# A change to a kernel

A Trainium2 kernel in Tile. Each change is traced through the code before it is run; then its result is given, and at the end why.

## The inputs

From the reference program:

~~~python
D_MODEL = 2048
BATCH = 1
SEQ = 256
DEPTH = 1
HEAD_DIM = 128
SB_HEADS = 6
SB_BLOCK = 128
DIL_GROUPS = ((128, 1), (512, 4), (2048, 16))
DIL_HEADS_PER_GROUP = 2
DIL_HEADS = DIL_HEADS_PER_GROUP * len(DIL_GROUPS)
GLA_HEADS = 4
GLA_DK = 128
GLA_DV = 256
GLA_GATE_RANK = 16
GLA_GATE_TAU = 16.0
GLA_CHUNK = 64
N_BRANCH = 3
D_FF = -(-8 * D_MODEL // (3 * 256)) * 256
N_MOD = 6
EPS = 1e-6
SB_W = SB_HEADS * HEAD_DIM
DIL_W = DIL_HEADS * HEAD_DIM
DIL_OUT_W = DIL_HEADS_PER_GROUP * HEAD_DIM
GLA_QK_W = GLA_HEADS * GLA_DK
GLA_V_W = GLA_HEADS * GLA_DV
IN_SPLITS = (SB_W, SB_W, SB_W, DIL_W, DIL_W, DIL_W, GLA_QK_W, GLA_QK_W, GLA_V_W, GLA_V_W, GLA_GATE_RANK, N_BRANCH * D_MODEL)
IN_WIDTH = sum(IN_SPLITS)
kernel_name = "hybrid_sb_dilated_gla_adaln_block"
_drawn_inputs = setup_inputs
def setup_inputs(seed: int = 0) -> dict:
    key = jax.random.key(seed)
    ks = jax.random.split(key, 20)
    L, D = DEPTH, D_MODEL
    def normal(k, shape, scale):
        return jax.random.normal(k, shape, jnp.float32) * scale
    return {
        "x": normal(ks[0], (BATCH, SEQ, D), 1.0),
        "c": normal(ks[1], (BATCH, D), 1.0),
        "w_ada": normal(ks[2], (L, D, N_MOD * D), 0.5 * D ** -0.5),
        "b_ada": normal(ks[3], (L, N_MOD * D), 0.02),
        "norm1_gain": 1.0 + normal(ks[4], (L, D), 0.02),
        "norm2_gain": 1.0 + normal(ks[5], (L, D), 0.02),
        "w_in": normal(ks[6], (L, D, IN_WIDTH), D ** -0.5),
        "sb_q_gain": 1.0 + normal(ks[7], (L, HEAD_DIM), 0.02),
        "sb_k_gain": 1.0 + normal(ks[8], (L, HEAD_DIM), 0.02),
        "dil_q_gain": 1.0 + normal(ks[9], (L, HEAD_DIM), 0.02),
        "dil_k_gain": 1.0 + normal(ks[10], (L, HEAD_DIM), 0.02),
        "w_gla_a": normal(ks[11], (L, GLA_GATE_RANK, GLA_QK_W), GLA_GATE_RANK ** -0.5),
        "b_gla_a": normal(ks[12], (L, GLA_QK_W), 0.02),
        "gla_out_gain": 1.0 + normal(ks[13], (L, GLA_DV), 0.02),
        "w_br_sb": normal(ks[14], (L, SB_W, D), SB_W ** -0.5),
        "w_br_dil": normal(ks[15], (L, DIL_OUT_W, D), DIL_OUT_W ** -0.5),
        "w_br_gla": normal(ks[16], (L, GLA_V_W, D), GLA_V_W ** -0.5),
        "w_out": normal(ks[17], (L, D, D), D ** -0.5),
        "w_ffn_in": normal(ks[18], (L, D, 2 * D_FF), D ** -0.5),
        "w_ffn_out": normal(ks[19], (L, D_FF, D), D_FF ** -0.5),
    }
def setup_inputs(seed=0):
    import zlib
    import numpy as np
    out = dict(_drawn_inputs(seed))
    spreads = {}
    factors = {'norm1_gain': 8.0,
     'norm2_gain': 8.0,
     'sb_q_gain': 28.673,
     'sb_k_gain': 30.827,
     'dil_q_gain': 8.0,
     'dil_k_gain': 8.0,
     'w_gla_a': 2.965,
     'b_gla_a': 41.957,
     'gla_out_gain': 8.0}
    for name, (base, spread) in spreads.items():
        noise = np.random.default_rng([zlib.crc32(name.encode()), seed]).standard_normal(out[name].shape)
        drawn = base * np.exp(spread * noise) if base else spread * noise
        out[name] = __import__('jax').numpy.asarray(drawn.astype(out[name].dtype))
    for name, factor in factors.items():
        out[name] = (out[name] * factor).astype(out[name].dtype)
    return out
~~~

## The kernel

This version passes the check below. Parts that the changes do not touch are left out, as marked.

~~~python
from contextlib import ExitStack, contextmanager, nullcontext
import numpy as np
import concourse.bass as bass
import concourse.tile as tile
from concourse import mybir
from concourse.masks import make_identity
from concourse._compat import with_exitstack
F32 = mybir.dt.float32
F32R = mybir.dt.float32r
U8 = mybir.dt.uint8
AF = mybir.ActivationFunctionType
ALU = mybir.AluOpType
AX = mybir.AxisListType
P = 128
T = 256
NT = T // P
D = 2048
KC = D // P
DFF = 5632
NB = 512
EPS = 1e-6
COL_A = 7680
COL_G = 7696
BLK_G = COL_A // 512
N_SB = 6
N_DIL = 6
# ... lines 27 to 33 stand in the diff
WARM = (8, 2, 2, 2, 1, 2, 2, 4)
BADA = 58
RATE_FIRST, RATE_NEXT = 0.95, 0.9
BLOCKS_X, BLOCKS_Y, BLOCKS_Z = (1, 2, 3, 4), (5, 6, 7, 8), (9, 10, 11, 12, 0)
TWO = 3
VISITS = ((BLOCKS_Z, 1, 5, 5, 7), (BLOCKS_Y, 3, 7, 7, 9), (BLOCKS_X, 4, 9, 9, 11),
          (BLOCKS_Y, 7, 11, 11, 13), (BLOCKS_Z, 5, 10, 13, 16))
LAST = {b: (k0, KC) for bs, k0 in ((BLOCKS_X, 9), (BLOCKS_Y, 11), (BLOCKS_Z, 10)) for b in bs}
GLA_LEVELS = (1, 2, 4, 8, 16, 32, 64)
NFF = 11
N2_AT = (10, 11)
FAST = range(2, 11)
OUT_UNITS = (4, 5, 6, 3)
OUT_A = tuple((p, 0) for p in range(8)) + tuple(x for i in range(6) for x in ((8 + i, 1), (14 + i, 0))) + ((20, 0), (21, 0))
OUT_B = ((0, 0), (1, 0)) + tuple(x for a, b in zip((8, 9, 10, 11, 12, 13, 6, 7), (2, 3, 4, 5, 14, 15, 16, 17)) for x in ((a, 1), (b, 0)))
PAIRS = ((0, 0), (1, 0), (5, 1), (2, 0), (6, 1), (7, 1), (3, 0), (4, 0))
PAIRS_4 = ((0, 0), (1, 0), (4, 1), (5, 1), (2, 0), (6, 1), (7, 1), (3, 0))
GATE_PAIRS_2 = ((0, 0), (1, 0), (4, 1), (2, 0), (3, 0), (5, 1), (6, 0), (7, 0))
GATE_PAIRS_3 = ((0, 0), (1, 0), (4, 1), (2, 0), (5, 1), (3, 0), (6, 1), (7, 0))
FOUR = (2, 3, 5, 6, 8)
RANK = 16
ROW_N1, ROW_N2, ROW_SBQ, ROW_SBK, ROW_DILQ, ROW_DILK, ROW_GB, ROW_GG = 16, 32, 48, 49, 50, 51, 52, 56
def shape_constants():
    i = np.arange(P)
    low = (i[:, None] > i[None, :]).astype(np.float32)
    bias = np.where(i[:, None] < i[None, :], 0.0, -1e30).astype(np.float32)
# ... lines 60 to 63 left out
    for window, dil in ((128, 1), (512, 4), (2048, 16)):
        ok = (delta >= 0) & (delta % dil == 0) & (delta <= window)
        dist.append(np.where(ok, delta, 1e30).astype(np.float32))
    dist = np.stack(dist, axis=1)
    masks = []
    for lv in GLA_LEVELS:
        seg = (i[:, None] // (2 * lv)) == (i[None, :] // (2 * lv))
        masks.append(seg & ((i[:, None] // lv) % 2 == 0) & ((i[None, :] // lv) % 2 == 1))
    masks.append(i[:, None] == i[None, :])
    masks = np.stack(masks, axis=1).astype(np.float32)
    return {"k_low": low, "k_bias": bias, "k_dist": dist, "k_lvl": masks}
@with_exitstack
def trunk(ctx: ExitStack, tc: tile.TileContext, I, out):
# ... lines 77 to 79 left out
    wp = ctx.enter_context(tc.tile_pool(name="wp", bufs=4))
    sp = ctx.enter_context(tc.tile_pool(name="sp", bufs=3))
    away = ctx.enter_context(tc.tile_pool(name="away", bufs=1, space=bass.MemoryType.DRAM))
# ... lines 83 to 85 left out
    def nm(base):
        uid[0] += 1
        return f"{base}_{uid[0]}"
    def S(tag, shape, dtype=F32):
        return slot.tile(shape, dtype, tag=tag, name=nm(tag))
    def small(shape, dtype=F32, bufs=8):
        return sp.tile(shape, dtype, tag="tiny", name=nm("tiny"), bufs=bufs)
    def scr(shape, dtype=F32):
        return sp.tile(shape, dtype, tag="scr", name=nm("scr"))
    def acc_bank(shape=None):
        return psa.tile(shape or [P, NB], F32, tag="acc", name=nm("acc"))
    def misc_bank(shape):
        return psm.tile(shape, F32, tag="misc", name=nm("misc"))
    @contextmanager
    def prio(offset=AHEAD):
        with tc.high_priority(offset=offset):
            start = tc.cur_priority
            yield
            n = tc.cur_priority - start
        tc.cur_priority += n
    state = {"rate": 0.0}
    bg = []
    after = []
    later = []
    def tick(n):
        state["due"] = state.get("due", 0.0) + n
        while state["due"] >= 1.0:
            state["due"] -= 1.0
            for work in (bg, after):
                if work and next(work[0], "end") == "end":
                    work.pop(0)
    def flush():
# ... lines 118 to 123 stand in the diff
        parts = []
        step, w = 2, NB
        with prio() if ahead else nullcontext():
            for ka in range(k0, k1, step):
                n = min(step, k1 - ka)
                raw = raw_tile(state.get("load_raws", ()))
                state["load"] = nc.sync.dma_start(raw[:, :n, :], src[b, :, ka : ka + n, :])
                i = len(spare) - (k1 - ka)
                if i >= 0:
                    hi = S(spare[i], [P, step, w], F32R)
                    lo = S(spare[i + 1], [P, step, w], F32R)
                else:
                    hi = wp.tile([P, step, w], F32R, tag="whi", name=nm("whi"), bufs=4)
                    lo = wp.tile([P, step, w], F32R, tag="wlo", name=nm("wlo"), bufs=4)
                if i >= 0 and late is not None:
                    state["casts_after"] = late
                with tc.issue_after(state["casts_after"]) if "casts_after" in state else nullcontext():
                    state["cast"] = nc.scalar.copy(hi[:, :n, :], raw[:, :n, :])
                state["split"] = nc.vector.tensor_tensor(lo[:, :n, :], raw[:, :n, :], hi[:, :n, :].bitcast(F32), op=ALU.subtract)
                parts += [(hi[:, i, :], lo[:, i, :]) for i in range(n)]
        if late is not None:
            state.pop("casts_after", None)
# ... lines 146 to 150 left out
    def block(pss, act, src, k0, k1, b, base=0, w=None, tiles=range(NT), go_on=False, more=False, seeded=False,
              steps=None, pace=None):
        if w is None:
            w = load_weights(src, k0, k1, b)
        if pace is None:
            pace = 1.0 if tiles[-1] == NT - 1 else 0.0
        for k in range(k0, k1):
            if (k - k0) % 2 == 0:
                tick(state["rate"] * pace)
            if k - k0 == DEFER and later:
                with tc.issue_after(state["mm"].ins), prio():
                    later.pop()()
            if steps and k - k0 in steps:
                with tc.issue_after(state["mm"].ins), prio():
                    steps[k - k0]()
            wh, wl = w[k - k0]
            for t in tiles:
                h, l = act(base + k, t)
                mm3(pss[t], h, l, wh, wl, k == k0 and not go_on, k == k1 - 1 and not more, seeded)
# ... lines 170 to 179 left out
        return (S(tag, [P, 2, NB], F32R) for tag in tags)
    def load_pair(src, p, b0, b1, fast, tags):
        def raw_at(b):
            raw = raw_tile(state.get("more_raws", ()))
            nc.sync.dma_start(raw, src[b, :, 2 * p : 2 * p + 2, :])
            return raw
        def sub(dst, x, y):
            chain = state.get("chain")
            with tc.issue_after(chain.ins) if chain is not None else nullcontext():
                done = nc.vector.tensor_tensor(dst, x, y, op=ALU.subtract)
# ... lines 190 to 192 left out
        def split(src):
            n = src.shape[1]
# ... lines 195 to 198 left out
            else:
                hi = wp.tile([P, 2, NB], F32R, tag="whi", name=nm("whi"), bufs=4)
                lo = wp.tile([P, 2, NB], F32R, tag="wlo", name=nm("wlo"), bufs=4)
            nc.scalar.copy(hi[:, :n, :], src)
            state["split"] = sub(lo[:, :n, :], src, hi[:, :n, :].bitcast(F32))
            return [(hi[:, i, :], lo[:, i, :]) for i in range(n)]
        with prio():
            if not fast:
                return [split(raw_at(b0)), split(raw_at(b1))]
            r0, r1 = raw_at(b0), raw_at(b1)
            b11, b21 = split(r0)
# ... lines 210 to 212 left out
            (b22,) = split(r1[:, 1:2])
            sub(tb[:, 0], r1[:, 1], ta[:, 0])
            sub(tb[:, 1], r0[:, 1], tb[:, 0])
            t1, t3 = split(ta)
            t2, t4 = split(tb)
            return b11, b21, b22, t1, t3, t2, t4
    def fast_products(src, b0, b1, order, at, sums, own, other, tags, hooks={}, more=False, look=None):
        ws, splits = [], []
        def load(n):
            while len(ws) < min(n, len(order)):
                ws.append(load_pair(src, order[len(ws)][0], b0, b1, order[len(ws)][1], tags))
                splits.append(state["split"])
        soon = AHEAD if hooks or more else 2 * AHEAD
# ... lines 226 to 236 left out
        for n, (p, fast) in enumerate(order):
            if look:
                state["split"] = splits[min(n + 1, end - 1)]
# ... lines 240 to 244 left out
            if n == 1 and later:
                with tc.issue_after(state["mm"].ins), prio():
                    later.pop()()
# ... lines 248 to 251 left out
            if fast:
# ... lines 253 to 258 left out
                for dst, (h, l), (wh, wl) in zip((p1, o[0][0], o[1][0], p5, p7, p6, o[0][1]), lefts, w):
                    mm3(dst, h, l, wh, wl, n == first_fast and any(dst is x for x in shared), n == last_fast)
            else:
                for c in range(2):
                    for t in range(NT):
                        for k in range(2):
                            h, l = at(2 * p + k, t)
                            closed = n == end - 1 and not more or merged or (c, t) == (1, 1) and n == last_plain
# ... lines 267 to 281 left out
        nc.vector.tensor_tensor(lo, ps, hi.bitcast(F32), op=ALU.subtract)
# ... lines 283 to 296 left out
    def spread(v, quarters, tag, first=False):
# ... lines 298 to 304 left out
        def behind():
            return nullcontext() if first else tc.issue_after(state["mm"].ins)
# ... lines 307 to 311 left out
        for q, dst in enumerate(quarters):
# ... lines 313 to 322 left out
            else:
                state.setdefault("spreads", []).append((dst, ps))
    def rsqrt_parts(ss, inv_n, shape):
# ... lines 326 to 329 left out
        nc.scalar.activation(y, y, AF.Exp, scale=-0.5)
# ... lines 331 to 334 left out
    def rsqrt(ss, inv_n, shape):
# ... lines 336 to 339 left out
        nc.scalar.activation(y, y, AF.Exp, scale=-0.5)
# ... lines 341 to 347 left out
    HALF = D // 2
    def columns_of(name):
        return const.tile([P, 2, KC], F32, name=name)
    def load_column(raw, seg, j, half):
        o = (seg * KC + j) * P
        return state.get("ada_queue", nc.sync).dma_start(raw, I["ada_t"][o : o + P, half * HALF : (half + 1) * HALF])
    def column_mac(v, seg, j, half, raw):
        o = BADA + seg * KC + j
        part = v[:, 0, j : j + 1]
        return nc.vector.tensor_tensor_reduce(
            out=raw, in0=raw, in1=cB[:, half * HALF : (half + 1) * HALF], scale=1.0,
# ... lines 359 to 364 left out
    ADA_TAGS = ("T4", "T5", "OS0", "OS1", "OS2", "OD")
# ... lines 366 to 368 left out
    def in_order(engines=("PE", "Activation", "DVE")):
        traced = nc.cur_bb.bb.instructions
        n = len(traced)
        yield
        for i in traced[n:]:
            if i.engine.name in engines:
                if i.engine in queue:
                    tc.add_manual_dep(
                        i, queue[i.engine].name,
                        mybir.DependencyInfo(mybir.DependencyClass.NoSync, mybir.DependencyReason.DATA), reason="in_order",
                    )
                queue[i.engine] = i
    mod1 = {SEG_SHIFT1: columns_of("shift1"), SEG_SCALE1: columns_of("scale1")}
    def gains(k):
        return (mod1[seg][:, 1, k : k + 1] for seg in (SEG_SHIFT1, SEG_SCALE1))
    def chunk_macs(k, raws):
        for seg, raw in zip((SEG_SCALE1, SEG_SHIFT1), (raws[:2], raws[2:])):
            for half in range(2):
# ... lines 387 to 392 stand in the diff
            if k % 4 == 0:
                with tc.issue_after(state["split"].ins if "split" in state else queue[mybir.EngineType.DVE]):
                    normed(state["root"], k, k + 4)
            for seg in (SEG_SCALE1, SEG_SHIFT1):
                for half in range(2):
                    with prio():
                        raw = S(ADA_TAGS[count % len(ADA_TAGS)], [P, HALF])
                        load_column(raw, seg, k, half)
                        with tc.issue_after(queue[mybir.EngineType.DVE]):
                            column_mac(mod1[seg], seg, k, half, raw)
                    count += 1
# ... lines 404 to 411 stand in the diff
        return S(ring["tags"][ring["n"] % len(ring["tags"])], shape, dtype)
    macs = []
    def mac():
        v, seg, j, half, raw, done = macs.pop(0)
        with tc.issue_after(state["split"].ins):
            column_mac(v, seg, j, half, raw)
        if done is not None:
            after.append(done)
    def ada_segment_steps(v, seg, done):
        for j in range(KC):
            for half in range(2):
                while len(macs) >= len(ring["tags"]) - ring.get("spare", len(ring["tags"]) > 3):
                    mac()
                raw = araw([P, HALF])
                with prio(), tc.issue_after(state["loads_after"]) if "loads_after" in state else nullcontext():
                    load_column(raw, seg, j, half)
                macs.append((v, seg, j, half, raw, done if (j, half) == (KC - 1, 1) else None))
# ... lines 429 to 434 left out
    def silu_of_c():
        c = vec[:, :KC]
        turned = small([P, KC])
        nc.scalar.activation(turned, c, AF.Exp, scale=-1.0)
# ... lines 439 to 452 left out
    def root_of(sums):
        act = nc.scalar.activation
        v, y, z, r = (x for x in S("X0", [P, 4, T]).rearrange("p a t -> a p t"))
        first = xT[0][:, 0, :]
        act(y, sums, AF.Ln, bias=eps_c[:, 0:1], scale=1.0 / D)
        nc.vector.tensor_scalar(v, sums, 1.0 / D, EPS, op0=ALU.mult, op1=ALU.add)
        act(y, y, AF.Exp, scale=-0.5)
        act(z, y, AF.Square)
        nc.vector.tensor_tensor(first, first, y, op=ALU.mult)
        nc.vector.tensor_mul(z, z, v)
        nc.vector.tensor_scalar(z, z, -0.5, 1.5, op0=ALU.mult, op1=ALU.add)
        nc.vector.tensor_tensor(first, first, z, op=ALU.mult)
        nc.vector.tensor_mul(r, y, z)
        return r
    def normed(r, k0, k1):
        x = xT[k0 // 4][:, k0 % 4 : (k1 - 1) % 4 + 1]
        nc.vector.tensor_tensor(x, x, r.unsqueeze(1).to_broadcast([P, k1 - k0, T]), op=ALU.mult)
    def keep_warm(n):
        ps = acc_bank()
        for _ in range(n):
            nc.tensor.matmul(ps, ones_r, wide, start=True, stop=True)
# ... lines 474 to 485 stand in the diff
            nc.scalar.activation(hf, src, AF.Identity, bias=sh, scale=sc)
        nc.vector.tensor_tensor(hT[1][k // 4][:, k % 4, :], hf, hi.bitcast(F32), op=ALU.subtract)
    def h_at(k, t):
        c = slice(t * P, (t + 1) * P)
        return hT[0][k // 4][:, k % 4, c], hT[1][k // 4][:, k % 4, c]
    w_in = I["w_in"]
    A = [None] * 13
    carried = []
    def proj_block(k0, k1, b, w=None, carry=False, steps=None, bank=acc_bank):
        go_on = bool(carried)
        pss = carried.pop() if go_on else [bank([P, NB]) for _ in range(NT)]
        seeded = A[b] is not None and not go_on
        if seeded:
            with prio():
                for t in range(NT):
                    nc.scalar.copy(pss[t], A[b][:, t, :])
        block(pss, h_at, w_in, k0, k1, b, w=w, go_on=go_on or seeded, more=carry, seeded=seeded or go_on, steps=steps)
        if carry:
            carried.append(pss)
            return
        evict(b, pss)
    def evict(b, pss):
        with prio():
            if A[b] is None:
                A[b] = S(f"A{b}", [P, NT, NB])
            for t in range(NT):
                nc.scalar.copy(A[b][:, t, :], pss[t])
    pending = []
    def seed(b, pss):
        with prio():
            for t in range(NT):
                nc.scalar.copy(pss[t], A[b][:, t, :])
    def visit(k0, k1, b, bank, carry):
        pss = [bank([P, NB]) for _ in range(NT)]
        seed(b, pss)
        w = load_weights(w_in, k0, k1, b)
# ... lines 522 to 527 stand in the diff
        rows = [S(tag, [P, 4, 2 * P] if i < 4 else [P, HALF]) for i, tag in enumerate(FIRST_TAGS)]
        raws, parts = {}, {}
        def load_mods(k, which):
            for i in which:
                load_column(rows[4 * k + i], (SEG_SCALE1, SEG_SHIFT1)[i // 2], k, i % 2)
        def raw_at(tag):
            return S(tag, [P, 2, NB]) if tag else wp.tile([P, 2, NB], F32, tag="raw", name=nm("raw"))
        def load_two(k, b, single=False, tag=None):
            raw = raws[k, b] = raw_at(tag)
            for n in range(2) if single else (slice(0, 2),):
                if single:
                    nc.sync.dma_start(raw[:, n, :], w_in[b + n, :, k, :])
                else:
                    nc.sync.dma_start(raw, w_in[b : b + 2, :, k, :].rearrange("b p c -> p b c"))
        def load_one(k, b, tag):
            raw = raws[k, b] = raw_at(tag)
            nc.sync.dma_start(raw[:, 0, :], w_in[b, :, k, :])
        def cast_one(k, b):
            hi = wp.tile([P, 2, NB], F32R, tag="whi", name=nm("whi"), bufs=4)
            lo = wp.tile([P, 2, NB], F32R, tag="wlo", name=nm("wlo"), bufs=4)
            nc.scalar.copy(hi[:, 0], raws[k, b][:, 0])
            parts[k, b] = hi[:, 0, :], lo[:, 0, :]
            parts[k, b, "lows"] = [
                lambda: nc.vector.tensor_tensor(lo[:, 0], raws[k, b][:, 0], hi[:, 0].bitcast(F32), op=ALU.subtract)
            ]
        def cast_two(k, b, single=False):
            hi = wp.tile([P, 2, NB], F32R, tag="whi", name=nm("whi"), bufs=4)
            lo = wp.tile([P, 2, NB], F32R, tag="wlo", name=nm("wlo"), bufs=4)
            for n in (0, 1) if single else (slice(0, 2),):
                nc.scalar.copy(hi[:, n], raws[k, b][:, n])
            for n in range(2):
                parts[k, b + n] = hi[:, n, :], lo[:, n, :]
            parts[k, b, "lows"] = [
                lambda n=n: nc.vector.tensor_tensor(lo[:, n], raws[k, b][:, n], hi[:, n].bitcast(F32), op=ALU.subtract)
                for n in ((0, 1) if single else (slice(0, 2),))
            ]
        def lows(k, b):
            parts[k, b, "lows"].pop(0)()
# ... lines 566 to 583 left out
        with in_order():
# ... lines 585 to 613 left out
            squares(0, "X1", sums)
            keep_warm(WARM[2])
            squares(1, "X2", sums)
            keep_warm(WARM[3])
            squares(2, "AR0", sums)
            on_pe(0)
            squares(3, "AR1", sums)
# ... lines 621 to 628 left out
            load_one(0, 0, "X1")
            load_mods(1, (2, 3))
            load_two(0, 5, tag="X2")
            load_two(0, 7, tag="AR0")
            load_two(1, 5, tag="AR1")
# ... lines 634 to 636 left out
            load_two(2, 5, tag="KD")
# ... lines 638 to 640 left out
            for i, seg in enumerate((SEG_SCALE1, SEG_SHIFT1)):
                col = slice(i * P, (i + 1) * P)
                nc.vector.tensor_tensor_reduce(
                    out=part[:, col], in0=mods[:, col], in1=ident if i else diag, scale=1.0,
# ... lines 645 to 648 left out
            make_h(0, True)
# ... lines 650 to 696 left out
            make_h(1)
# ... lines 698 to 703 left out
            for k in range(TWO):
                if k == 2:
                    cast_two(2, 5)
                    make_h(2)
                    lows(2, 5)
                    cast_two(2, 7)
                    lows(2, 7)
                for b in BLOCKS_Y:
                    start_block(b, k)
        pending.extend((b, banks[b]) for b in (5, 6, 8, 7))
        return load_two, cast_two, lows, parts
    def first_visit():
        held = {}
        for n, b in enumerate(BLOCKS_X):
            w = load_weights(w_in, 1, 3, b)
            evict(*pending.pop(0))
            held[b] = [(acc_bank, misc_bank)[n % 2]([P, NB]) for _ in range(NT)]
# ... lines 721 to 726 stand in the diff
                    load_two(3, b)
                    cast_two(3, b)
                    lows(3, b)
            block(held[b], h_at, w_in, 3, 4, b, w=[parts[3, b]], go_on=True, seeded=True)
            pending.append((b, held[b]))
            next(chunks)
    with prio(30000):
        load_two, cast_two, lows, parts = first_chunks()
    qg_sb = const.tile([P, 2], F32, name="qgains")
    rs = P**-0.5
    nc.vector.tensor_scalar(qg_sb[:, 0:1], vec[:, ROW_SBQ : ROW_SBQ + 1], rs, None, op0=ALU.mult)
# ... lines 738 to 744 stand in the diff
        visit(k0, k1, b, acc_bank if last or n % 2 == 0 else misc_bank, last)
        while steps < 4 * (until - TWO):
            next(chunks, None)
# ... lines 748 to 753 stand in the diff
    near, far = S("KD", [P, 2, 3 * P]), S("X0", [P, 3 * P])
    dist = [near[:, 0, :], near[:, 1, :], far]
    lvl = kc[:, 2:4, :].bitcast(U8).rearrange("p a (b c) -> p (a b) c", c=P)
    lvl_f = S("T4", [P, len(GLA_LEVELS) + 1, P])
    wga = kc[: 2 * RANK, 4:8, :].rearrange("p a b -> p (a b)")
    with prio():
        nc.sync.dma_start(low, I["k_low"])
        nc.sync.dma_start(bias, I["k_bias"])
        nc.sync.dma_start(lvl_f, I["k_lvl"])
        for i in range(2):
            nc.sync.dma_start(wga[i * RANK : (i + 1) * RANK, :], I["w_gla_a"])
    nc.scalar.copy(low_r, low)
    nc.gpsimd.tensor_copy(lvl, lvl_f)
    nc.sync.dma_start(near, I["k_dist"][:, 0:2, :])
    nc.sync.dma_start(far, I["k_dist"][:, 2, :])
    def head(c, t):
        return A[c // 4][:, t, (c % 4) * P : (c % 4 + 1) * P]
    def head2(c):
        return A[c // 4][:, :, (c % 4) * P : (c % 4 + 1) * P]
    def heads(b):
        return A[b].rearrange("p t (h d) -> p t h d", d=P)
    def qk_norm(parts):
        n = sum(h1 - h0 for _, h0, h1, _ in parts)
        ss = small([P, NT, n])
        places, o = [], 0
        for b, h0, h1, _ in parts:
            for t in range(NT):
                for h in range(h0, h1):
                    junk = scr([P, P])
                    i = o + h - h0
                    nc.scalar.activation(junk, heads(b)[:, t, h, :], AF.Square, accum_out=ss[:, t, i : i + 1])
            places.append(slice(o, o + h1 - h0))
            o += h1 - h0
        r = rsqrt(ss.rearrange("p t h -> p (t h)"), 1.0 / P, [P, NT * n])
        r = r.rearrange("p (t h) -> p t h", t=NT)
# ... lines 789 to 795 stand in the diff
        for b, h0, h1, gain in parts:
            for h in range(h0, h1, 2):
                ps = misc_bank([P, NT, 2, P])
                for t in range(NT):
                    for i in range(2):
                        with tc.issue_after(behind) if behind is not None else nullcontext():
                            nc.tensor.transpose(ps[:, t, i, :], heads(b)[:, t, h + i, :], ident)
                nc.scalar.activation(heads(b)[:, :, h : h + 2, :], ps, AF.Copy, scale=gain(h))
    W3 = 3 * P
    osb = None
    sb_q = lambda h: qg_sb[:, 0:1]
    sb_k = lambda h: vec[:, ROW_SBK : ROW_SBK + 1]
    sb_parts = ((0, 0, 4, sb_q), (1, 0, 4, lambda h: sb_q(h) if h < 2 else sb_k(h)), (2, 0, 4, sb_k))
    def stick_breaking():
        os_ = [S(f"OS{j}", [P, 2, 2, T], F32R) for j in range(3)]
        hi = [o[:, 0] for o in os_]
        lo = [o[:, 1] for o in os_]
        both = bias.unsqueeze(1).to_broadcast([P, 2, P])
        live = {}
        def scores(h):
# ... lines 816 to 824 left out
            nc.scalar.activation(soft, soft, AF.Exp, scale=-1.0)
            nc.scalar.activation(soft, soft, AF.Ln, bias=1.0)
# ... lines 827 to 851 left out
    def gla():
        hl = S("T6", [P, KC, 2, RANK], F32R)
        raw = wp.tile([P, KC, RANK], F32, tag="raw", name=nm("raw"))
        with prio():
            nc.sync.dma_start(raw, I["w_a"])
            hi, lo = hl[:, :, 0, :], hl[:, :, 1, :]
            nc.scalar.copy(hi, raw)
            nc.vector.tensor_tensor(lo, raw, hi.bitcast(F32), op=ALU.subtract)
# ... lines 860 to 870 left out
        for i, b in enumerate((9, 10, 11, 12)):
            steps = {1: lambda: sb_step(2 * i), 3: lambda: sb_step(2 * i + 1)}
            if i == 0:
                steps[2] = lambda: qk_turn(sb_parts[2:], state["mm"].ins)
            proj_block(*LAST[b], b, steps=steps)
        with tc.issue_after(state["mm"].ins), prio():
            sb_step(8)
        pre = S("T0", [P, N_GLA * T])
        suf = S("T1", [P, N_GLA * T])
        pv = pre.rearrange("p (h t) -> p h t", h=N_GLA)
        for h2 in range(2):
# ... lines 882 to 885 left out
            for i in range(2):
                h = 2 * h2 + i
                nc.scalar.activation(pv[:, h, :], ps[:, i, :], AF.Identity, bias=vec[:, ROW_GB + h : ROW_GB + h + 1])
        nc.scalar.activation(suf, pre, AF.Abs)
        nc.scalar.activation(suf, suf, AF.Exp, scale=-1.0)
        nc.scalar.activation(suf, suf, AF.Ln, bias=1.0)
# ... lines 892 to 894 left out
        for b, sc in ((9, rs), (10, 1.0)):
            banks = []
            for h2 in range(2):
# ... lines 898 to 901 left out
                banks.append(ps)
            v = A[b].rearrange("p a (b t) -> p (a b) t", t=T)
            for h2 in range(2):
                nc.scalar.activation(
                    v[:, 2 * h2 : 2 * h2 + 2, :], banks[h2].rearrange("p h t d -> p h (t d)"), AF.Copy, scale=sc
                )
            qk.append(A[b].rearrange("p a b -> p (a b)"))
# ... lines 909 to 940 left out
        for li, L in enumerate(GLA_LEVELS + (P,)):
# ... lines 942 to 944 left out
            nc.scalar.activation(fv[:, :, 0, :], sw[:, :, 0, :], AF.Exp, scale=1.0 / 16.0)
            nc.scalar.activation(fv[:, :, 1, :], pw[:, :, 1, :], AF.Exp, scale=1.0 / 16.0)
# ... lines 947 to 966 left out
        for t in range(NT):
# ... lines 968 to 978 left out
            og.append(o)
# ... lines 980 to 985 left out
    def dilated():
# ... lines 987 to 990 left out
        def scores(h0, h1):
            for h in range(h0, h1):
# ... lines 993 to 1003 left out
                for t, (a, b) in enumerate(spans):
                    nc.scalar.activation(
                        lg[:, a:b], lg[:, a:b], AF.Exp, bias=nmx[:, t : t + 1], accum_out=sm[:, t, h : h + 1]
# ... lines 1007 to 1034 left out
    def mixture(prob):
        oT = S("OD", [P, 2, 2, T], F32R)
        def turn(j):
            out = []
            for g in range(3):
# ... lines 1040 to 1044 left out
                out.append(pT)
# ... lines 1046 to 1054 left out
        def first():
            turned.append(turn(0))
        def second():
            products(0, turned[0])
            turned.append(turn(1))
        return oT, {6: first, 9: second, 12: lambda: products(1, turned[1])}
    mod2 = {}
    def columns(seg, v):
        if seg == SEG_SCALE2:
            scaled_gain(v, ROW_N2, 0, KC)
        mod2[seg] = v[:, 1, :]
        yield
    def rows_of(name, v, tags):
        rows = [S(tag, [P, 2 * NB]) for tag in tags]
        quarters = [a[:, c : c + NB] for a in rows for c in (0, NB)]
        yield from spread(v[:, 1, :], quarters, {"gate1": "T6", "gate2": "X0"}[name])
        state[name] = quarters
    def background():
        for seg in (SEG_SHIFT2, SEG_SCALE2, SEG_GATE1, SEG_GATE2):
            v = gate2_v if seg == SEG_GATE2 else columns_of(f"mod_{seg}")
            done = {SEG_GATE1: lambda: rows_of("gate1", v, ("T4", "T5")), SEG_GATE2: lambda: None}.get(seg, lambda: columns(seg, v))
# ... lines 1076 to 1081 stand in the diff
    state["rate"] = RATE_FIRST
    for b in range(0, 3):
        proj_block(*LAST[b], b)
    state["rate"] = 0.0
    qk_norm(sb_parts)
    proj_block(*LAST[3], 3)
    state["rate"] = RATE_IN
    proj_block(*LAST[4], 4)
    state["load_raws"] = ("X1", "X2")
    proj_block(*LAST[5], 5)
    qk_turn(sb_parts[:2], state["mm"].ins)
    sb_hi, sb_lo, sb_step = stick_breaking()
    og, og_norms = gla()
    state["rate"] = RATE_NEXT
    for b in range(6, 9):
        proj_block(*LAST[b], b)
    qk_norm(dil_parts)
    state["rate"] = RATE_MID
    ring["tags"] = ("AR0", "AR1", "KC", "OD")
    dil_scores, dil_weights = dilated()
    dil_steps = {
        7: lambda: qk_turn(dil_parts[:2], state["mm"].ins),
        10: lambda: qk_turn(dil_parts[2:], state["mm"].ins),
# ... lines 1105 to 1108 left out
    for j in range(2):
# ... lines 1110 to 1115 left out
        rr.append(r)
    gtags = (("A2", "A3", "A4"), ("A7", "A8", "T0"), ("X0", "X1", "X2"), ("A2", "A3", "A4"))
# ... lines 1118 to 1129 left out
    def gate_pair(br, order, own, other, rooms, raws=()):
        state["rate"] = RATE_PAIRS[br]
        state["more_rooms"], state["more_raws"] = rooms, raws
# ... lines 1133 to 1141 left out
    def sums_of_h(p0, n, scratch, tags):
        j, c = p0 // 2, slice(0, 2 * n)
        full = S(scratch[0], [P, 4, T])[:, c]
        with tc.issue_after(state["split"].ins):
            nc.vector.tensor_tensor(full, hT[0][j][:, c].bitcast(F32), hT[1][j][:, c].bitcast(F32), op=ALU.add)
        sf = S(scratch[1], [P, 4, 2, P])[:, :, :n]
        sums_of(sf, [full[:, :, t * P : (t + 1) * P] for t in range(NT)], slice(0, 2 * n, 2), slice(1, 2 * n, 2))
        if n == 2:
            hi, lo = (S(tag, [P, 4, n, P], F32R) for tag in tags)
        else:
            hl = S(tags[0], [P, 2, 4, n, P], F32R)
            hi, lo = hl[:, 0], hl[:, 1]
        nc.scalar.copy(hi, sf)
        state["split"] = nc.vector.tensor_tensor(lo, sf, hi.bitcast(F32), op=ALU.subtract)
        for m in range(n):
            h_sums[p0 + m] = [(hi[:, i, m, :], lo[:, i, m, :]) for i in range(4)]
    h_sums = {}
    with prio():
        groups = dil_weights()
        mixture_rows(*groups)
    state["rate"] = RATE_GATES
    gate_block(0, 0)
# ... lines 1164 to 1169 stand in the diff
    ogT = ([], [])
    for br in range(3):
        nc.scalar.activation(gates[0, br], gates[0, br], AF.Sigmoid)
    for j in range(2):
        sg = rr[j]
        with tc.issue_after(state["lse"].ins):
            nc.scalar.activation(sg, sg, AF.Silu)
        for t in range(NT):
            for h in (2 * j, 2 * j + 1):
                o, c = og[t][:, h, :], t * N_GLA + h
                with tc.issue_after(state["rows"].ins):
                    nc.vector.scalar_tensor_tensor(
                        o, o, og_norms[:, c : c + 1], sg[:, t, h % 2 * T : (h % 2 + 1) * T], op0=ALU.mult, op1=ALU.mult
                    )
    gtag = (("A11", "A12"), ("A5", "A6"))
    for j in range(2):
        hi = S(gtag[0][j], [P, 4, T], F32R)
        lo = S(gtag[1][j], [P, 4, T], F32R)
        for t in range(NT):
# ... lines 1189 to 1193 left out
            for par in range(2):
                gcol = vec[:, ROW_GG + par : ROW_GG + par + 1]
                src = ps[:, par:4:2, :]
                dh = hi[:, par:4:2, t * P : (t + 1) * P]
                dl = lo[:, par:4:2, t * P : (t + 1) * P]
                nc.scalar.activation(dh, src, AF.Copy, scale=gcol)
                nc.vector.scalar_tensor_tensor(dl, src, gcol, dh.bitcast(F32), op0=ALU.mult, op1=ALU.subtract)
        ogT[0].append(hi)
        ogT[1].append(lo)
# ... lines 1203 to 1213 left out
    def transpose_split(src, hi, lo, t, bank=misc_bank):
        ps = bank([P, 4, P])
        for i in range(4):
            nc.tensor.transpose(ps[:, i, :], src[:, i * P : (i + 1) * P], ident)
        c = slice(t * P, (t + 1) * P)
        split_from_psum(hi[:, :, c], lo[:, :, c], ps)
    def y_block(n, banks=(acc_bank, misc_bank, acc_bank)):
        y = S("T3", [P, NT, NB])
        for br, (src, kc, act) in enumerate(
            ((I["w_br_sb"], 6, sb_at), (I["w_br_dil"], 2, dil_at), (I["w_br_gla"], 8, gla_at))
        ):
            pss = [banks[br]([P, NB]) for _ in range(NT)]
            block(pss, act, src, 0, kc, n)
# ... lines 1227 to 1230 left out
                        nc.vector.tensor_mul(y[:, t, :], g, pss[t])
                    else:
                        nc.vector.tensor_mul(g, g, pss[t])
                        nc.vector.tensor_add(y[:, t, :], y[:, t, :], g)
        hi = S(ytags[n][0], [P, 4, T], F32R)
        lo = S(ytags[n][1], [P, 4, T], F32R)
        def turn():
            for t in range(NT):
                transpose_split(y[:, t, :], hi, lo, t)
        later.append(turn)
        yT.append((hi, lo))
    sums_of_h(4, 2, ("X1", "X2"), ("T1", "T2"))
    ring["tags"], ring["spare"] = ("AR0", "AR1", "KD"), 1
    state["raws"] = -1
    gate_pair(0, GATE_PAIRS_2, acc_bank, misc_bank, (("X1", "X2"), ("A9", "A10")), ("T0",))
    gate_pair(1, GATE_PAIRS_3, misc_bank, acc_bank, (("A9", "A10"), ("X1", "T0"), ("T4", "T5")), ("X2", "A8"))
    gate_pair(2, GATE_PAIRS_3, acc_bank, misc_bank, (("A9", "A10"), ("T4", "T5")), ("T0", "X2"))
# ... lines 1248 to 1254 stand in the diff
    X2_TAGS = ("A8", "A2", "A3", "A4")
    x2 = []
    def load_x2(n):
        xr = S(X2_TAGS[n], [P, NT, NB])
# ... lines 1259 to 1265 stand in the diff
        state["load_raws"] = ("T0", "A7", "X0", "X1", "X2")
    y_block(3)
    tc.keep_in_program_order(nc.scalar.preload_act_table_set("natural_log_exp_and_others"))
    def y_at(k, t):
        c = slice(t * P, (t + 1) * P)
        return yT[k // 4][0][:, k % 4, c], yT[k // 4][1][:, k % 4, c]
    while "gate1" not in state:
        tick(1)
    gate1 = state["gate1"]
    x2ss = const.tile([P, NT, 4], F32, name="x2ss")
    def residual(n, t, ps):
        xr = x2[n][:, t, :]
        tmp = scr([P, NB])
        nc.vector.tensor_mul(tmp, gate1[n], ps)
        nc.vector.tensor_add(xr, xr, tmp)
        junk = scr([P, NB])
        nc.scalar.activation(junk, xr, AF.Square, accum_out=x2ss[:, t, n : n + 1])
# ... lines 1283 to 1292 left out
    def norm2_turn(t, xs):
        c = slice(t * P, (t + 1) * P)
        banks = []
        for j in range(KC // 4):
# ... lines 1297 to 1299 left out
            banks.append(ps)
        for j, ps in enumerate(banks):
            hf = S(("OD", "T6")[j - 2], [P, 4, P]) if t == 0 and j >= 2 else scr([P, 4, P])
            h2_raw[j, t] = hf
            for i in range(4):
                k = 4 * j + i
                sh, sc = sh2[:, k : k + 1], sc2[:, k : k + 1]
                if j % 2:
                    nc.vector.tensor_scalar(hf[:, i, :], ps[:, i, :], sc, sh, op0=ALU.mult, op1=ALU.add)
                else:
                    nc.scalar.activation(hf[:, i, :], ps[:, i, :], AF.Identity, bias=sh, scale=sc)
            hi = h2[0][j][:, :, c]
            done = nc.scalar.copy(hi, hf)
            if (j, t) == (0, 0):
                state["late_casts"] = done.ins
            nc.vector.tensor_tensor(h2[1][j][:, :, c], hf, hi.bitcast(F32), op=ALU.subtract)
    h2_raw = {}
    x2_away = []
    def put_away(n):
        x2_away.append(away.tile([P, NT, NB], F32, tag=f"x2_{n}", name=nm("x2")))
        nc.gpsimd.dma_start(x2_away[n], x2[n])
    def bring_back(n, tag):
        x2[n] = S(tag, [P, NT, NB])
        nc.sync.dma_start(x2[n], x2_away[n])
    ring["tags"] = ("A12", "KD", "KC", "H7")
    for n in range(1, 4):
        load_x2(n)
    for n in range(3):
        state["rate"] = RATES_OP[n]
        pss = [acc_bank() for _ in range(NT)]
        block(pss, y_at, I["w_out"], 0, KC, n)
        with prio():
            for t in range(NT):
# ... lines 1333 to 1339 stand in the diff
    ring["tags"] = ("A12", "KD", "KC")
    while SEG_SCALE2 not in mod2:
        tick(1)
    sh2, sc2 = mod2[SEG_SHIFT2], mod2[SEG_SCALE2]
    h2 = ([S(f"H{j}", [P, 4, T], F32R) for j in range(4)], [S(f"H{4 + j}", [P, 4, T], F32R) for j in range(4)])
    for t in range(NT):
        ps = acc_bank()
        block({t: ps}, y_at, None, 0, KC, 0, w=w, tiles=(t,), steps={N2_AT[0]: lambda: norm2_turn(0, xs)} if t else None,
              pace=0)
        with prio(2 * AHEAD):
            residual(3, t, ps)
            xs = norm2_rows(t)
    put_away(3)
    def h2_at(k, t):
        c = slice(t * P, (t + 1) * P)
        return h2[0][k // 4][:, k % 4, c], h2[1][k // 4][:, k % 4, c]
    ftags = ["A0", "A1", "A5", "A6", "A7", "A9", "A10", "A11", "A12", "T0", "T1", "T2", "T3", "T4", "T5", "OS0",
             "ada", "ada", "AR1", "A4", "H0", "H1"]
    w_ff = I["w_ffn_in"]
    def sums_of_h2():
        out = {}
        for g, tags in ((3, ("OS1", "OS2")), (2, ("AR0", "X0"))):
            sf = S("AR1", [P, 4, 2, P])
            sums_of(sf, [h2_raw[g, t] for t in range(NT)], slice(0, 4, 2), slice(1, 4, 2))
            hi, lo = (S(tag, [P, 4, 2, P], F32R) for tag in tags)
            nc.scalar.copy(hi, sf)
            nc.vector.tensor_tensor(lo, sf, hi.bitcast(F32), op=ALU.subtract)
            for n in range(2):
                out[2 * g + n] = [(hi[:, j, n, :], lo[:, j, n, :]) for j in range(4)]
        return out
    MORE_ROOMS = ((("X1", "X2"), NFF), (("A2", "A3"), NFF), (("A4", "A8"), 10), (("T4", "T5"), 7))
    MORE_RAWS = (("AR1", 10), ("ada", 9))
    def rooms_until(i, rooms):
        return tuple(tags for tags, end in rooms if i < end)
    def fast_unit(i):
        own, other = (acc_bank, misc_bank) if i % 2 else (misc_bank, acc_bank)
# ... lines 1376 to 1381 stand in the diff
            flush()
        state["more_rooms"], state["more_raws"] = rooms_until(i, MORE_ROOMS), rooms_until(i, MORE_RAWS)
        if i in FAST:
            pg, pu = fast_unit(i)
        else:
            state["rate"] = RATES_FFN[2 * i]
            pg = [acc_bank() for _ in range(NT)]
        if i in FAST:
            pass
        elif i == 0:
            w = load_weights(w_ff, 0, KC, 0, spare=("A9", "A10", "A0", "A1", "T1", "T2", "T4", "T5"), late=state["late_casts"])
            state["loads_after"] = state["load"].ins
            for t in range(NT):
                block(pg, h2_at, None, 0, KC, 0, w=w, tiles=(t,), steps=None if t else {N2_AT[1]: lambda: norm2_turn(1, xs)}, pace=0.5)
        else:
            block(pg, h2_at, w_ff, 0, KC, i)
        if i == 0:
            h2s = sums_of_h2()
        sgs = []
        with prio():
            for t in range(NT):
                sg = scr([P, NB])
                nc.scalar.activation(sg, pg[t], AF.Silu)
                sgs.append(sg)
        if i not in FAST:
            state["rate"] = RATES_FFN[2 * i + 1]
            state.pop("loads_after", None)
# ... lines 1409 to 1421 left out
        later.append(turn)
        act.append((hi, lo))
# ... lines 1424 to 1434 left out
    OUT_TAGS = ("AR0", "A8")
# ... lines 1436 to 1439 left out
    def sums_of_unit(n):
# ... lines 1441 to 1445 left out
        hi, lo = (S(tag, [P, 4, 2, P], F32R) for tag in (("H2", "H3"), ("H4", "H5"), ("H6", "H7"), ("OD", "KD"))[n])
        nc.scalar.copy(hi, sf)
        nc.vector.tensor_tensor(lo, sf, hi.bitcast(F32), op=ALU.subtract)
        for m in range(2):
            out_sums[2 * e + m] = [(hi[:, j, m, :], lo[:, j, m, :]) for j in range(4)]
    state["more_rooms"] = (("X1", "X2"),)
    state["more_raws"] = ("OD", "KD")
# ... lines 1453 to 1473 left out
    o = fast_products(w_fo, 2, 3, OUT_B, act_at, out_sums, misc_bank, acc_bank, OUT_TAGS, more=True)
# ... lines 1475 to 1486 left out
    block(pss, act_at, None, CUT, KF - LASTK, 0, w=w, tiles=(1,), go_on=True, more=True, seeded=True)
# ... lines 1488 to 1536 left out
~~~

## The check

Each version is built for the chip and then run in the instruction-level simulator with its race detector on. The run must end, and the outputs must be finite and agree with the reference within bounds. A version can fail by a data race, a semaphore race, a deadlock, NaN or inf, wrong values, a read of memory that it has not written, or a refusal by the build. The simulator fills memory that was never written with NaN and refuses most reads of bytes that still belong to an earlier tile. Tile gives a tile its slot at its first write; tiles of one tag take their slots in the order in which the code first writes them, while other ready work may be reordered; a deadlock over slots is found when the kernel is built.

## Change 1, to the kernel above

~~~diff
--- before.py
+++ after.py
@@ -27,7 +27,7 @@
 N_GLA = 4
 SEG_SHIFT1, SEG_SCALE1, SEG_GATE1, SEG_SHIFT2, SEG_SCALE2, SEG_GATE2 = range(6)
 RATE_IN, RATE_MID, RATE_GATES, RATE_PAIRS, RATE_Y, RATE_LAST = 0.7, 0.7, 0.65, (0.3, 0.12, 0.12), 0.65, 0.68
-RATES_OP, RATES_FFN = (0.4, 0.3, 0.0), (0.6, 0.75, 0.6, 0.5)
+RATES_OP, RATES_FFN = (0.4, 0.3, 0.0), (0.75, 0.9, 0.7, 0.6)
 LOOK = 3
 DEFER = 4
 AHEAD = 4000
@@ -118,6 +118,13 @@
         while bg or after:
             tick(1)
     def raw_tile(more):
+        if "turns" in state:
+            want = (*more, 0, 1, 2, 3)
+            turns = [x for x in state["turns"] if x in want]
+            turns += [x for x in want if x not in turns]
+            tag, *state["turns"] = turns
+            state["turns"].append(tag)
+            return S(tag, [P, 2, NB]) if tag in more else wp.tile([P, 2, NB], F32, tag="raw", name=nm("raw"))
         i = state["raws"] = (state.get("raws", -1) + 1) % (4 + len(more))
         return S(more[i], [P, 2, NB]) if i < len(more) else wp.tile([P, 2, NB], F32, tag="raw", name=nm("raw"))
     def load_weights(src, k0, k1, b, spare=(), ahead=True, late=None):
@@ -387,6 +394,9 @@
                 column_mac(mod1[seg], seg, k, half, raw[half])
             if seg == SEG_SCALE1:
                 scaled_gain(mod1[seg], ROW_N1, k, k + 1)
+    def h_due():
+        if "h_due" in state:
+            make_h(state.pop("h_due"), after=state["cast"])
     def ada_chunks(k0, k1):
         count = 0
         for k in range(k0, k1):
@@ -404,8 +414,9 @@
                     if half and seg == SEG_SCALE1:
                         scaled_gain(mod1[seg], ROW_N1, k, k + 1)
                     if half and seg == SEG_SHIFT1:
-                        make_h(k)
+                        state["h_due"] = k
                     yield
+                    h_due()
     ring = {"tags": ("AR0", "AR1"), "n": 0}
     def araw(shape, dtype=F32):
         ring["n"] += 1
@@ -474,12 +485,13 @@
     wide = S("H2", [P, NB], F32R)
     nc.vector.tensor_copy(wide, ones[:, 0:1].to_broadcast([P, NB]))
     hT = ([S(f"H{j}", [P, 4, T], F32R) for j in range(4)], [S(f"H{4 + j}", [P, 4, T], F32R) for j in range(4)])
-    def make_h(k, early=False):
+    def make_h(k, early=False, after=None):
         sh, sc = gains(k)
         src = xT[k // 4][:, k % 4, :]
         hf = scr([P, T])
         hi = hT[0][k // 4][:, k % 4, :]
-        nc.scalar.activation(hi, src, AF.Identity, bias=sh, scale=sc)
+        with tc.issue_after(after.ins if hasattr(after, "ins") else after) if after is not None else nullcontext():
+            nc.scalar.activation(hi, src, AF.Identity, bias=sh, scale=sc)
         if early:
             nc.vector.tensor_scalar(hf, src, sc, sh, op0=ALU.mult, op1=ALU.add)
         else:
@@ -522,6 +534,7 @@
         with tc.issue_after(state["cast"].ins):
             for _ in range(min(2, len(pending))):
                 evict(*pending.pop(0))
+        h_due()
         block(pss, h_at, w_in, k0, k1, b, w=w, go_on=True, more=carry, seeded=True)
         (carried if carry else pending).append(pss if carry else (b, pss))
     def first_chunks():
@@ -721,6 +734,7 @@
             seed(b, held[b])
             block(held[b], h_at, w_in, 1, 3, b, w=w, go_on=True, more=True, seeded=True)
             next(chunks)
+        h_due()
         for b in BLOCKS_X:
             if b % 2:
                 with prio():
@@ -738,7 +752,8 @@
     nc.vector.tensor_scalar(qg_sb[:, 1:2], vec[:, ROW_DILQ : ROW_DILQ + 1], rs, None, op0=ALU.mult)
     chunks, steps = ada_chunks(TWO, KC), 8
     visits = [(b, k0, k1, m0 + (m1 - m0) * (n + 1) / len(bs)) for bs, k0, k1, m0, m1 in VISITS for n, b in enumerate(bs)]
-    state["load_raws"], state["raws"] = ("X1", "X2", "AR0", "AR1", "KC", "KD"), 6
+    state["load_raws"] = ("X1", "X2", "AR0", "AR1", "KC", "KD")
+    state["turns"] = [1, 2, 3, *state["load_raws"], 0]
     first_visit()
     for n, (b, k0, k1, until) in enumerate(visits):
         last = n == len(visits) - 1
@@ -748,6 +763,7 @@
             steps += 1
     for _ in chunks:
         pass
+    h_due()
     kc = S("KC", [P, 8, P])
     low_r, bias = S("T3", [P, P], F32R), kc[:, 1, :]
     low = S("T5", [P, P])
@@ -789,7 +805,7 @@
         for (b, h0, h1, _), c in zip(parts, places):
             for t in range(NT):
                 v = heads(b)[:, t, h0:h1, :]
-                nc.vector.tensor_tensor(
+                state["split"] = nc.vector.tensor_tensor(
                     v, v, r[:, t, c].unsqueeze(2).to_broadcast([P, h1 - h0, P]), op=ALU.mult
                 )
     def qk_turn(parts, behind=None):
@@ -1076,6 +1092,7 @@
             yield from ada_segment_steps(v, seg, done())
         yield from last_macs()
     gate2_v = columns_of("gate2")
+    state["ada_queue"] = nc.gpsimd
     bg.append(background())
     state["load_raws"] = ("X1", "X2", "OS1", "OS2")
     ring["tags"] = ("AR0", "AR1", "OD")
@@ -1164,6 +1181,7 @@
     ring["tags"] = ("AR0", "AR1", "KC", "KD")
     od, turns = mixture(groups[0])
     state["load_raws"] = ()
+    del state["turns"]
     gate_block(0, 1, turns)
     sums_of_h(6, 1, ("X1", "X2"), ("T3",))
     gate_block(0, 2)
@@ -1248,7 +1266,6 @@
     ring["tags"] = ("AR0", "AR1", "KC", "KD")
     ring["spare"] = 2
     state["rate"] = RATE_Y
-    state["ada_queue"] = nc.gpsimd
     y_block(0, (misc_bank, acc_bank, acc_bank))
     y_block(1)
     y_block(2)
@@ -1259,7 +1276,7 @@
         nc.sync.dma_start(xr, I["x_blocks"][n])
         x2.append(xr)
     load_x2(0)
-    state["load_raws"] = ("T0", "A7")
+    state["load_raws"], state["turns"] = ("T0", "A7"), [0, 1, 2, 3]
     state["rate"] = RATE_LAST
     for br in range(3):
         gate_block(3, br)
@@ -1333,7 +1350,7 @@
                 residual(n, t, pss[t])
             put_away(n)
     ring.pop("spare")
-    state["load_raws"] = ()
+    state["load_raws"] = ("X0", "X1", "X2")
     while macs:
         mac()
     w = load_weights(I["w_out"], 0, KC, 3, spare=("T0", "AR0", "AR1", "OS1", "OS2", "OD", "A7", "A11"))
@@ -1376,6 +1393,8 @@
         return fast_products(w_ff, i, NFF + i, PAIRS_4 if i in FOUR else PAIRS, h2_at, h2s, own, other, ("OD", "KD"))
     ring["tags"] = ("A12", "KD", "KC", "T0", "A7", "A11")
     act = []
+    state["load_raws"] = ()
+    del state["turns"]
     state["raws"], state["tiles"] = 1, 0
     for i in range(NFF):
         if i == FAST[0]:
~~~

### Trace

1. The hunks in order, without judgement.
- `RATES_FFN` becomes `(0.75, 0.9, 0.7, 0.6)`: tick rates for FFN units 0 and 1.
- `raw_tile` gains a branch on `state["turns"]`, choosing among slot tags and the `raw` tag of `wp`.
- `h_due()` is added. In `ada_chunks`, `make_h(k)` becomes `state["h_due"] = k`, with `h_due()` after the yield. It touches hT (H0 to H7), `scr`, xT and mod1.
- `make_h` takes `after`, an `issue_after` round the first activation.
- `visit`, `first_visit` and the end of the chunk loop call `h_due()`.
- `state["raws"] = 6` becomes a `turns` list of ten.
- `qk_norm` stores its last multiply in `state["split"]`.
- `state["ada_queue"] = nc.gpsimd` moves from the y blocks up to the background's start.
- `del state["turns"]` before `gate_block(0, 1)`; `turns` set again at `("T0", "A7")`; deleted again before the FFN.
- `load_raws` for block 3 of `w_out` goes from `()` to `("X0", "X1", "X2")`.

2. `RATES_FFN`. Index `2 * i` and `2 * i + 1` is read only for `i not in FAST`, so i = 0 and 1 use the four entries. A faster tick consumes `background()` sooner. Could an altered ring phase reuse a tag while its `column_mac` is still pending? Ring position at the switch to `("A12", "KD", "KC", "T0", "A7", "A11")` depends on ticks before the FFN, and `RATES_OP`, `RATE_LAST` and the others are unchanged. After the switch, the sequence of loads and macs is fixed by the generator; the rate only places it among the blocks. Act tiles of units 0 and 1 use A0, A1, A5, A6, which are not in the ring. Unit 2 would use A7, and `flush()` under `i == FAST[0]` precedes it. An early end is harmless: gate2's `done()` is `None`, and `tick` skips empty lists.

3. `raw_tile` by hand, first trips. `more` is `("X1","X2","AR0","AR1","KC","KD")`, `want` has ten entries, and `turns = [1,2,3,X1,X2,AR0,AR1,KC,KD,0]`. Trip 1 takes 1, which is not in `more`, so a `wp` raw; trips 2 and 3 likewise; trip 4 takes X1; trip 10 takes 0. The old index went 7, 8, 9, 0, ..., 6: the same sequence. `tag, *state["turns"] = turns` assigns the rest, then `append(tag)` rotates. The list is never empty because 0 to 3 are always wanted.

4. Change of `more`. At the background it becomes X1, X2, OS1, OS2: AR0, AR1, KC and KD drop out, OS1 and OS2 join the end. Can KC be handed out while `kc` lives? `kc = S("KC")` comes after the last visit, and the printed next loads are those of `proj_block(*LAST[b], b)` after `load_raws` was replaced; the filter `if x in want` closes it. OS1 and OS2: `load_raws = ("X1", "X2")` precedes block 5 and `stick_breaking`, so a later raw cannot take an OS slot from `os_`.

5. Could a new order make a slot cycle? Here a cycle needs an old tile used, in code order, at or after the new tile's first write. Each raw of `load_weights` is written by its DMA and read by only the cast and the subtraction of the same loop trip. So a raw never outlives its trip, and the concern reduces to other tiles holding a tag while a raw is asked for. Sets of tags are unchanged except in step 11; only the position within the round changes. Some left-out bodies (`dilated`, `mixture`) could hold X1 or X2; the printed lines show no such hold across a `load_weights` call.

6. `h_due` is the main risk: each h column must be written in code before a matmul reads it, or the read precedes the write. `ada_chunks(TWO, KC)` starts at k = 3 with four yields per k. In `first_visit`, the first loop reads `1, 3`, that is h 1 and 2, made by `first_chunks`. Its four `next` calls end with `h_due = 3`; the added `h_due()` makes h 3; the second loop reads `3, 4`. Closed. Its four `next` calls leave `h_due = 4`.

7. Visits. First: (9, 1, 5) reads h 1 to 4; `h_due()` stands before `block`, so h 4 is written. Then until = 5.4 gives 4 × 2.4 = 9.6, so steps go 8 to 10. The last Z has until = 7.0 and steps 16: k = 3 to 6 done with 6 pending. Y reads `3, 7`, up to 6, made by `h_due()` at its first visit. Y ends at 9, X reads `4, 9`, up to 8. X ends at 11, Y reads up to 10. Y ends at 13, Z reads `5, 10`. The last ends at 16, and `for _ in chunks` resumes the generator, whose trailing `h_due()` makes h 15 before `proj_block(10..16)` on block 0.

8. Middle trip: until = 6.2 gives 12.8, so step 12 ends k = 5 and step 13 resumes with `h_due()` before k = 6 is loaded. Only one k is ever pending, so the overwrite of `state["h_due"]` cannot lose one. `normed` at k = 8 acts on xT[2] after h 7 is made from xT[1]. Gains stand in column k of mod1, which later chunks do not rewrite.

9. The edge to `state["cast"]`. It is set by `load_weights` in every visit and in `first_visit`, so the key exists; `.ins` is used elsewhere on the same object. Could the cast wait on this h? The cast needs a raw and a `whi` slot. With five k's, three `whi` tiles are taken per visit and four exist, so a cast may wait for the previous block's matmuls, whose h columns were all written earlier. No cycle. hf stays on `scr`, written and read inside `make_h`.

10. `ada_queue` on gpsimd. The load copies F32 from DRAM to SBUF with no cast and no transpose, legal for a DMA from GpSimd; PSUM is not touched. Completion is waited for through Tile's semaphores. The Trainium skill warns that SWDGE descriptors starve while a DVE 2-port operation holds the shared port; that costs time only. `loads_after` names a Sync instruction, so its edge does not bind gpsimd loads. The gpsimd copy of `lvl` needs T4, whose earlier readers are done without any background load. Closed.

11. `load_raws` of block 3. The blocks 0 to 2 of `w_out` already used T0, A7, X0, X1, X2. Block 3 takes T0 and A7 as spares, and X0 to X2 remain; between are only residuals on `scr` and `put_away`. `sums_of_h2` takes X0 later in code, after these raws' last reads. `norm2_rows` is left out but is called after this load.

12. `turns` deletions. First set before `first_visit`, deleted before `gate_block(0, 1)`; then `state.get("raws", -1)` supplies the removed key, and `raws = -1` is set before the gate pairs. Set again at `("T0", "A7")`, deleted before `state["raws"] = 1`. `load_pair` runs only outside those spans in the printed code. Each `del` finds its key.

13. `qk_norm`. `tensor_tensor` returns an instruction as in `load_weights`; later macs and `state["split"].ins` point back to an earlier DVE instruction, an edge in code order.

14. Weighing: no printed line meets a fault. The riskiest new access is the first matmul read of h 4, 6, 8 and the like after deferral, closed by `h_due()` before `block` in `visit`. The residue is left-out holders of X1 and X2 under the new rotation. The forecast is that the check is passed.

Verdict before the run: it passes the check (chance of passing: 88 in 100).

### Result

The version passed the check. It also gave the right result on a Trainium2 chip.

## Why change 1 passed

A near version read memory that it had not written, or went out of bounds:

~~~text
RuntimeError: Attempt to read data for sbuf tensor H0_7_99 (id: 19) accessed memory that's uninitialized
~~~

From that version to this one:

~~~diff
--- before.py
+++ after.py
@@ -735,4 +735,5 @@
             block(held[b], h_at, w_in, 1, 3, b, w=w, go_on=True, more=True, seeded=True)
             next(chunks)
+        h_due()
         for b in BLOCKS_X:
             if b % 2:
~~~

The version holds because each deferred `make_h` is written in code before the first matmul that reads its column. This rule comes from the code, and the message shows its breach: a column read before its first write is uninitialized.

The narrowest place is `first_visit`. The first loop makes four `next(chunks)` calls. For k = 3 there are four yields, two segments by two halves, and the last one now only sets `state["h_due"] = k`. The next loop reads column 3 at once through `block(held[b], h_at, w_in, 3, 4, b, ...)`. Without a call between the loops, the fifth `next` would make column 3 only after that block was traced. The added `h_due()` after the first loop writes it first.

The near version lacks just that line. Its message names `H0_7_99`, and `h_at(3, t)` reads column 3 of H0, since `k // 4` is 0. The low half, H4, would be just as unwritten; that the failing read is this matmul is likely, as the message names no instruction. In the kernel before the change, `make_h(k)` stood ahead of the yield.

The other visits are kept right by `h_due()` before `block` in `visit`, and column 15 by the generator's own `h_due()` after its last yield, which `for _ in chunks` resumes; the call after that loop then finds nothing pending. The run on the chip gave the right result too.

The trace in hindsight. The forecast was right. Step 6 decided it, and its trips recount correctly. Step 8 is false at "step 13 resumes with `h_due()`" as the maker of column 5: until = 5.8 gives 11.2, so steps already stands at 12 when the third Z visit begins, and the `h_due()` in that `visit` makes column 5; the call at step 13 finds nothing. Step 11 is false at "between are only residuals on `scr` and `put_away`": `while macs: mac()` also stands there, on ring tags that hold no X0, X1 or X2. Step 2 took the act tags of units 0 to 2 from `ftags`, while their use is left out; step 5 left open holders of X1 and X2. The pass settles these doubts for this version.

To carry over. When a producer's trace is deferred past a generator's yield, count the yields and check that every consumer loop, the first above all, has the deferred call traced before its first read.
